# A change to a kernel

A Trainium2 kernel in Tile. Each change is traced through the code before it is run; then its result is given, and at the end why.

## The inputs

From the reference program:

~~~python
D_MODEL = 1024
BATCH = 1
SEQ = 1024
DEPTH = 1
RMS_EPS = 1e-6
SSD_D_INNER = 2 * D_MODEL
SSD_HEADDIM = 64
SSD_N_HEADS = SSD_D_INNER // SSD_HEADDIM
SSD_N_GROUPS = 4
SSD_D_STATE = 128
SSD_CONV = 4
SSD_CHUNK = 128
SSD_CONV_DIM = SSD_D_INNER + 2 * SSD_N_GROUPS * SSD_D_STATE
MLSTM_N_HEADS = 4
MLSTM_D_V = 2 * D_MODEL
MLSTM_D_QK = D_MODEL
MLSTM_HEAD_V = MLSTM_D_V // MLSTM_N_HEADS
MLSTM_HEAD_QK = MLSTM_D_QK // MLSTM_N_HEADS
MLSTM_CONV = 4
MLSTM_CHUNK = 128
D_FF = -(-(8 * D_MODEL) // (3 * 256)) * 256
IN_SPLITS = (SSD_D_INNER,
             SSD_CONV_DIM,
             SSD_N_HEADS,
             2 * MLSTM_D_QK,
             MLSTM_D_V,
             MLSTM_D_V,
             2 * MLSTM_N_HEADS,
             2 * D_MODEL)
D_IN_PROJ = sum(IN_SPLITS)
kernel_name = "hybrid_ssd_mlstm_gated_adaln_block"
_first_inputs = setup_inputs
_narrow_inputs = setup_inputs
~~~

The reference program's inputs, by name, type and shape:

~~~text
x: float32 [1, 1024, 1024]
c: float32 [1, 1024]
w_ada: float32 [1, 1024, 6144]
b_ada: float32 [1, 6144]
w_in: float32 [1, 1024, 13352]
ssd_conv_w: float32 [1, 4, 3072]
ssd_conv_b: float32 [1, 3072]
ssd_dt_bias: float32 [1, 32]
ssd_a_log: float32 [1, 32]
ssd_d: float32 [1, 32]
ssd_norm_w: float32 [1, 2048]
mlstm_conv_w: float32 [1, 4, 2048]
mlstm_conv_b: float32 [1, 2048]
mlstm_if_bias: float32 [1, 8]
mlstm_norm_w: float32 [1, 2048]
w_branch_ssd: float32 [1, 2048, 1024]
w_branch_mlstm: float32 [1, 2048, 1024]
w_out: float32 [1, 1024, 1024]
w_ffn_in: float32 [1, 1024, 5632]
w_ffn_out: float32 [1, 2816, 1024]
final_norm_w: float32 [1024]
~~~

## The kernel

This version passes the check below. Parts that the changes do not touch are left out, as marked.

~~~python
from contextlib import ExitStack
from itertools import chain
import concourse.bass as bass
import concourse.tile as tile
from concourse import mybir
from concourse.masks import make_identity
from concourse._compat import with_exitstack
F32 = mybir.dt.float32
F32R = mybir.dt.float32r
AF = mybir.ActivationFunctionType
ALU = mybir.AluOpType
ADD, SUB, MUL, MAX, MIN = ALU.add, ALU.subtract, ALU.mult, ALU.max, ALU.min
P = 128
S = 1024
D = 1024
KD = 8
NCH = 8
L = 128
FF = 2816
NFF = FF // P
EPS = 1e-6
# ... lines 22 to 28 stand in the diff
OFF_Q, OFF_K, OFF_V, OFF_O, OFF_IF, OFF_G = 5152, 6176, 7200, 9248, 11296, 11304
@with_exitstack
def hybrid_layer(ctx: ExitStack, tc: tile.TileContext, a: dict, out: bass.AP, dbg=None):
    nc = tc.nc
    V, A, G, T, Q = nc.vector, nc.scalar, nc.gpsimd, nc.tensor, nc.sync
    x_in = a["x"][0]
# ... lines 35 to 41 stand in the diff
    def mm_bank():
        return pm.tile([P, 512], F32, name="mm")
    def sc_bank():
        return pc.tile([P, 512], F32, name="sc")
# ... lines 46 to 52 stand in the diff
        return slice(hf * 512, hf * 512 + 512)
    acs_d = tc.dram_tile([32, S], F32, name="acs_d")
    ea_d = tc.dram_tile([32, S], F32, name="ea_d")
    md_d = tc.dram_tile([NCH, 4, 2, L], F32, name="md_d")
    sp_d = tc.dram_tile([2, 4, NCH], F32, name="sp_d")
    y_d = [tc.dram_tile([512, S], F32, name=f"y_d{i}") for i in range(4)]
    u_d = [tc.dram_tile([512, S], F32, name=f"u_d{i}") for i in range(4)]
    tg_d = tc.dram_tile([4096, S], F32, name="tg_d")
    gr_d = tc.dram_tile([2, D], F32, name="gr_d")
    x1_d = tc.dram_tile([S, D], F32, name="x1_d")
# ... lines 63 to 70 left out
    G.affine_select(out=mask01, in_=mask01, pattern=[[1, P]], compare_op=ALU.is_ge, fill=0.0, base=0, channel_multiplier=-1)
    maskn = cp.tile([P, P], F32, name="maskn")
    V.memset(maskn, 0.0)
    G.affine_select(out=maskn, in_=maskn, pattern=[[1, P]], compare_op=ALU.is_ge, fill=-1e30, base=0, channel_multiplier=-1)
    pk0, pk1, pk2 = (cp.tile([P, n], F32, name=f"pk{n}") for n in (56, 120, 112))
    def pack(dst, rows):
        pr = raw_tile()
        r0 = 0
        for src, n in rows:
            Q.dma_start(pr[r0:r0 + n, 0:P], src)
            r0 += n
        ps = sc_bank()
        T.transpose(ps[:, :r0], pr[:r0, 0:P], ident[:r0, :r0])
        V.tensor_copy(dst, ps[:, :r0])
# ... lines 85 to 88 left out
    cact = cp.tile([P, KD], F32, name="cact")
    cth = cp.tile([P, KD], F32, name="cth")
    A.activation(cth, pk0[:, 48:56], AF.Tanh, scale=0.5)
    V.scalar_tensor_tensor(cact, cth, 1.0, pk0[:, 48:56], ADD, MUL)
    V.tensor_scalar(cact, cact, 0.5, None, MUL)
    def split(raw):
        wh = wp.tile([P, 1024], F32R, name="wh", bufs=NWH)
        wl = wp.tile([P, 1024], F32R, name="wl", bufs=NWL)
        A.copy(wh, raw)
        V.tensor_tensor(wl, raw, f(wh), SUB)
        return wh, wl
    def k8(t):
        return t.rearrange("p (k n) -> p k n", n=P)
    def wload(src):
        raw = raw_tile()
# ... lines 104 to 115 stand in the diff
        Q.dma_start(k8(raw), w_ada[:, i * D + k * P:i * D + (k + 1) * P].rearrange("(k p) n -> p k n", p=P))
        if w:
            G.tensor_tensor(k8(raw), k8(raw), cact.unsqueeze(2).broadcast_to([P, KD, P]), MUL)
        else:
            for q in range(KD):
                A.activation(k8(raw)[:, q], k8(raw)[:, q], AF.Copy, scale=cact[:, q:q + 1])
        red = tz_tile("red")[:, 0:P]
        V.tensor_reduce(red, raw.rearrange("p (k n) -> p n k", n=P), mybir.AxisListType.X, ADD)
        ps = sc_bank()
        T.matmul(ps[:, 0:1], lhsT=red, rhs=ones[:, 0:1], start=True, stop=True)
        V.scalar_tensor_tensor(mod[:, w, k:k + 1], ps[:, 0:1], plus, b_ada[:, i * 8 + k:i * 8 + k + 1], ADD, ADD)
    def mod_steps(i, finish, slot):
        for hf in range(2):
            acc = ap.tile([P, 512], F32, name="acc", bufs=1)
            for k2 in range(KD // 2):
                raw = raw_tile().rearrange("p (k n) -> p k n", k=2)
                Q.dma_start(raw, w_ada[k2 * 256:(k2 + 1) * 256, i * D + hf * 512:i * D + hf * 512 + 512].rearrange("(k p) n -> p k n", p=P))
                for k in (0, 1):
                    if k2 + k == 0:
                        V.tensor_scalar(acc, raw[:, 0], cact[:, 0:1], None, MUL)
                    else:
                        V.scalar_tensor_tensor(acc, raw[:, k], cact[:, 2 * k2 + k:2 * k2 + k + 1], acc, MUL, ADD)
# ... lines 138 to 140 left out
    def mod_cols(acc, i, hf, w):
        ps = mm_bank()
        for j in range(4):
            T.matmul(ps[:, j:j + 1], lhsT=acc[:, j * P:(j + 1) * P], rhs=ones[:, 0:1], start=True, stop=True)
        V.scalar_tensor_tensor(mod[:, w, 4 * hf:4 * hf + 4], ps[:, :4], float(w - 2), b_ada[:, i * 8 + 4 * hf:i * 8 + 4 * hf + 4], ADD, ADD)
    def mod_row(acc, i, hf, w):
        row = tz_tile("mrow")[0:1]
        Q.dma_start(row, a["b_ada"][:, i * D + hf * 512:i * D + hf * 512 + 512])
        ps = mm_bank()
        T.matmul(ps[0:1, :], lhsT=ones[:, 0:1], rhs=acc, start=True, stop=True)
        V.tensor_tensor(row, ps[0:1, :], row, ADD)
        Q.dma_start(gr_d[w:w + 1, halves(hf)], row)
    def rms_scale(dst, ss, n):
        V.tensor_scalar(dst, ss, 1.0 / n, EPS, MUL, ADD)
        G.tensor_tensor(dst, dst, mhalf[:, :dst.shape[1]], ALU.pow)
    def to_feat(src, bank, k, w, b, hf):
        for t in range(4):
            T.transpose(bank[:, t * P:(t + 1) * P], src[t][:, k * P:(k + 1) * P], ident)
        A.activation(hf, bank, AF.Identity, scale=mod[:, w, k:k + 1], bias=mod[:, b, k:k + 1])
    def pair_of(hf, hh, hl, e=V):
        V.tensor_copy(hh, hf)
# ... lines 162 to 170 stand in the diff
    NG = 40
    raw = raw_tile()
    for c0, src, n in ((0, OFF_DT, 32), (32, OFF_IF, 8)):
        Q.dma_start(k8(raw)[:, :, c0:c0 + n], w_in[:, src:src + n].rearrange("(k p) n -> p k n", p=P))
    wgh = ap.tile([P, KD, NG], F32R, name="wgh", tag="t2b", bufs=2)
    wgl = ap.tile([P, KD, NG], F32R, name="wgl", tag="t2b", bufs=2)
    V.tensor_copy(wgh, k8(raw)[:, :, 0:NG])
    V.tensor_tensor(wgl, k8(raw)[:, :, 0:NG], f(wgh), SUB)
# ... lines 179 to 181 left out
    ss = cp.tile([P, 8], F32, name="ss")
    rs = cp.tile([P, 8], F32, name="rs")
    xt = []
    for t in range(8):
        xx = xf("xx")
        Q.dma_start(xx, x_in[t * P:(t + 1) * P, :])
        junk = crt("junk")
        A.activation(junk, xx, AF.Square, accum_out=ss[:, t:t + 1])
        rms_scale(rs[:, t:t + 1], ss[:, t:t + 1], D)
# ... lines 191 to 195 left out
    for k in range(KD):
# ... lines 197 to 201 left out
        for hf in range(2):
            fx = sc4("hf")[:, 0:512]
            to_feat(xt[4 * hf:4 * hf + 4], mm_bank(), k, 1, 0, fx)
            pair_of(fx, hh[:, halves(hf)], hl[:, halves(hf)], (V, G)[hf])
        for ps, (wh, wl), m in ((psg, wg, NG), (psb, wB, P)):
            for hf in range(2):
                for n, (ww, xx) in enumerate(((wh, hh), (wh, hl), (wl, hh))):
                    T.matmul(ps[:m, hf], lhsT=ww[:, k, :m], rhs=xx[:, halves(hf)], start=k == 0 and n == 0, stop=k == KD - 1 and n == 2)
# ... lines 210 to 216 left out
    cb_s = pk1[:, 96:120]
    cw_m = pk2[:, 0:64].rearrange("p (k t) -> p k t", k=4)
    cb_m = pk2[:, 64:80]
    nw_s = pk2[:, 80:96]
    nw_m = pk2[:, 96:112]
    dskip = cp.tile([P, 16], F32, name="dskip")
    db = raw_tile()[:, 0:32]
    Q.dma_start(db, a["ssd_d"].broadcast_to([P, 32]))
# ... lines 225 to 231 stand in the diff
            ps = mm_bank()
            n = 0
            for k in range(KD):
                hh, hl = hT[k]
                for ww, xx in ((wh, hh), (wh, hl), (wl, hh)):
                    T.matmul(ps, lhsT=ww[:, k, :], rhs=xx[:, halves(hf)], start=n == 0, stop=n == 23)
                    n += 1
            epi(hf, ps)
        next(later, None)
    def conv_tile(col, cw, cb, ti, pre=None):
        dst = xf("xf")
        cr = crt("cr")
        def epi(hf, ps):
            A.copy(cr[:, halves(hf)], ps)
            A.activation(dst[:, halves(hf)], ps, AF.Identity, scale=cw[:, 3, ti:ti + 1], bias=cb[:, ti:ti + 1])
        if pre is None:
# ... lines 248 to 251 left out
        for sh in (1, 2, 3):
            V.scalar_tensor_tensor(dst[:, sh:], cr[:, :S - sh], cw[:, 3 - sh, ti:ti + 1], dst[:, sh:], MUL, ADD)
        A.activation(cr, dst, AF.Tanh)
        V.scalar_tensor_tensor(dst, cr, 1.0, dst, ADD, MUL)
        return dst
    def gate_tile(j):
        def epi(hf, ps):
            tg = tz_tile("tz")
            A.activation(tg, ps, AF.Tanh, scale=0.5)
# ... lines 261 to 266 stand in the diff
        return ap.tile([P, NCH, NG], F32, name=name, tag=tag, bufs=NXF if tag == "xf" else 2)
    bias = cp.tile([NG, 1], F32, name="bias")
    Q.dma_start(bias[0:32], a["ssd_dt_bias"].rearrange("o h -> h o"))
    Q.dma_start(bias[32:40], a["mlstm_if_bias"].rearrange("o h -> h o"))
    fac = cp.tile([P, NG], F32, name="fac")
    Q.dma_start(fac[:, 0:32], a["ssd_a_log"].broadcast_to([P, 32]))
    A.activation(fac[:, 0:32], fac[:, 0:32], AF.Exp)
    V.memset(fac[:, 32:NG], 1.0)
    V.tensor_scalar(fac, fac, -1.0, None, MUL)
    g0 = sc4("g0")[0:NG]
    A.activation(g0, psg[:NG].rearrange("p two n -> p (two n)"), AF.Identity, bias=bias)
    ps = sc_bank()
    for c in range(NCH):
        T.transpose(ps[:, c * 64:c * 64 + NG], chv(g0)[:, c, :], ident[:NG, :NG])
    gt, e0, z0, q0 = g320("xf", "gt"), g320("t2c", "e0"), g320("t2c", "z0"), g320("xf", "q0")
# ... lines 282 to 285 left out
    A.activation(e0, gt, AF.Abs)
    A.activation(e0, e0, AF.Exp, scale=-1.0)
# ... lines 288 to 301 left out
    T.matmul(pcum, lhsT=mask01, rhs=flat(e0), start=True, stop=True)
    T.matmul(ptot, lhsT=ones, rhs=flat(e0), start=True, stop=True)
# ... lines 304 to 313 left out
    arow, erow = (ap.tile([P, 1024], F32, name=n, tag="t4", bufs=2)[0:32] for n in ("arow", "erow"))
# ... lines 315 to 328 left out
    mloc, mnew, min_, spr, gm, gl = (sm[:, i, :] for i in range(6))
# ... lines 330 to 355 left out
    A.activation(em_t, em_t, AF.Exp, scale=-1.0)
# ... lines 357 to 361 left out
    def ssd_bc(g):
        b = conv_tile(OFF_B + P * g, cw_s, cb_s, 16 + g, pre=psb if g == 0 else None)
        cc = conv_tile(OFF_C + P * g, cw_s, cb_s, 20 + g)
        cbm, bt = xf("cbm"), xf("bt")
        for q in range(2):
            ps = sc_bank()
            for c in range(4):
                sl = slice((4 * q + c) * L, (4 * q + c + 1) * L)
# ... lines 370 to 373 left out
            for c in range(4):
                sl = slice((4 * q + c) * L, (4 * q + c + 1) * L)
# ... lines 376 to 378 left out
    def ssd_pair(g, j, grp):
        cc, cbm, bt = grp
        r = 4 * g + j
        h0 = 2 * r
# ... lines 383 to 411 left out
        st = sc4("st")
# ... lines 413 to 418 left out
        for q in range(2):
# ... lines 420 to 424 left out
            for c in range(c0, 4):
                ch = 4 * q + c
                T.matmul(yy[:, 1, c * L:(c + 1) * L], lhsT=st[:, (ch - 1) * L:ch * L], rhs=cc[:, ch * L:(ch + 1) * L], start=True, stop=True)
            lo, hi = q * 512 + c0 * L, (q + 1) * 512
            V.tensor_tensor(Y[:, lo:hi], yy[:, 1, c0 * L:512], ebs[q][:, c0 * L:512], MUL)
            V.tensor_tensor(Y[:, lo:hi], yy[:, 0, c0 * L:512], Y[:, lo:hi], ADD)
            if q == 0:
                A.copy(Y[:, 0:L], yy[:, 0, 0:L])
        V.scalar_tensor_tensor(Y, xs, dskip[:, r:r + 1], Y, MUL, ADD)
        if r not in ZLATE:
            z_gate(r, Y)
        else:
            Q.dma_start(u_d[g][j * P:(j + 1) * P, :], Y)
    def z_gate(r, Y=None):
        dst = u_d[r // 4][(r % 4) * P:(r % 4 + 1) * P, :]
        if Y is None:
            Y = ld("Yz")
            Q.dma_start(Y, dst)
        def epi(hf, ps):
            sl = halves(hf)
            tz = tz_tile("tz")
            A.activation(tz, ps, AF.Tanh, scale=0.5)
# ... lines 447 to 452 stand in the diff
        else:
            for q in range(2):
                sq = tz_tile("sq")
                A.activation(sq, Y[:, halves(q)], AF.Square)
                G.tensor_tensor(sqacc[:, halves(q)], sqacc[:, halves(q)], sq, ADD)
    def ml_q(h):
        return [conv_tile(OFF_Q + 256 * h + P * j, cw_m, cb_m, 2 * h + j) for j in range(2)]
    def ml_k(h):
        return [conv_tile(OFF_K + 256 * h + P * j, cw_m, cb_m, 8 + 2 * h + j) for j in range(2)]
    def ml_v(h):
        vt = [xf("vt") for _ in range(4)]
        for u in range(2):
            col = OFF_V + 512 * h + 256 * u
            ws = []
            for kh in range(2):
                raw = raw_tile()
                Q.dma_start(raw.rearrange("p (k n) -> p k n", n=256), w_in[kh * 512:kh * 512 + 512, col:col + 256].rearrange("(k p) n -> p k n", p=P))
                ws.append([w.rearrange("p (k n) -> p k n", n=256) for w in split(raw)])
            for i in range(4):
                ps = mm_bank().rearrange("p (c n) -> p c n", c=2)
                for c in range(2):
                    sl = slice((2 * i + c) * L, (2 * i + c + 1) * L)
                    lo, hi = (0, 1, 2, 3), (4, 5, 6, 7)
                    if i + c == 0:
                        order = ((0, 0, lo), (1, 0, lo), (0, 1, lo), (0, 0, hi), (1, 0, hi), (0, 1, hi))
                    else:
                        order = ((0, 1, lo), (0, 1, hi), (0, 0, lo), (1, 0, lo), (0, 0, hi), (1, 0, hi))
                    ops = [(x_, w_, k) for x_, w_, ks in order for k in ks]
                    for n, (x_, w_, k) in enumerate(ops):
                        T.matmul(ps[:, c], lhsT=hT[k][x_][:, sl], rhs=ws[k // 4][w_][:, k % 4], start=n == 0, stop=n == 23)
# ... lines 483 to 488 stand in the diff
        V.memset(f(vhl[:, 0, 512:514]), 1.0)
        V.memset(f(vhl[:, 1, 512:514]), 0.0)
    VC = ((0, 256), (256, 514))
    def ml_scan(h, q, k, v):
        C = ap.tile([P, 2, 514], F32, name="C")
        CH = CL = None
        for c in range(NCH):
            sl = slice(c * L, (c + 1) * L)
            md = ap.tile([P, 2, L], F32, name="md", bufs=2)
            Q.dma_start(md, md_d[c, h, :, :].unsqueeze(0).broadcast_to([P, 2, L]))
            sps = sc_bank()
            for j in range(2):
                T.matmul(sps[:, 0:L], lhsT=k[j][:, sl], rhs=q[j][:, sl], start=j == 0, stop=j == 1)
            Dm = ap.tile([P, L], F32, name="Dm", tag="t05", bufs=2)
            V.scalar_tensor_tensor(Dm, md[:, 0, :], lib_t[:, c, h:h + 1], maskn, ADD, MIN)
# ... lines 504 to 507 left out
            V.tensor_tensor(sc[:, 1], Dm, f(sc[:, 0]), SUB)
            vps = v[c // 2][:, halves(c % 2)]
# ... lines 510 to 530 left out
            if c < NCH - 1:
# ... lines 532 to 534 left out
                kw = ap.tile([P, 2, 256], F32R, name="kw", tag="t2c", bufs=2)
# ... lines 536 to 539 left out
                for j in range(2):
                    cps = n2_bank()
                    js = slice(j * P, (j + 1) * P)
# ... lines 543 to 564 left out
            A.activation(ht.rearrange("p (i n) -> p i n", i=2), num[:, :, 0:256], AF.Copy, scale=sm4[:, 4:5])
            hps = sc_bank()
            for j in range(4):
                T.transpose(hps[:, j * P:(j + 1) * P], ht[:, j * P:(j + 1) * P], ident)
            if c % 2 == 0:
                yb = sc4("yb").rearrange("p (j l) -> p j l", j=4)
            A.copy(yb[:, :, (c % 2) * L:(c % 2 + 1) * L], hps.rearrange("p (j l) -> p j l", l=L))
            if c % 2 == 1:
                G.dma_start(y_d[h].rearrange("(j p) l -> p j l", p=P)[:, :, (c - 1) * L:(c + 1) * L], yb)
    gates = list(range(32))
    def gp(n):
        for _ in range(n):
            if gates:
                gate_tile(gates.pop(0))
    grp = ssd_bc(0)
    gp(2)
    for g in range(4):
        for j in range(4):
            ssd_pair(g, j, grp)
            if j == 1:
# ... lines 585 to 590 stand in the diff
        rb = sqacc
        ps = mm_bank()
        for c in range(8):
            T.matmul(ps[:, c:c + 1], lhsT=sqacc[:, c * P:(c + 1) * P], rhs=ones[:, 0:1], start=True, stop=True)
        V.tensor_scalar(rcol, ps[:, 0:8], 0.25 / 2048.0, EPS, MUL, ADD)
        G.tensor_tensor(rcol, rcol, mhalf, ALU.pow)
        V.tensor_scalar(rcol, rcol, 0.25, None, MUL)
        for c4 in range(2):
            ps = mm_bank()
            for c in range(4):
                dg = ap.tile([P, P], F32, name="dg", tag="t05", bufs=2)
                V.tensor_scalar(dg, ident, rcol[:, c4 * 4 + c:c4 * 4 + c + 1], None, MUL)
                T.matmul(ps[:, c * P:(c + 1) * P], lhsT=ones, rhs=dg, start=True, stop=True)
            A.copy(rb[:, c4 * 512:c4 * 512 + 512], ps)
        return rb
    zl = list(ZLATE)
    for h in range(4):
        ml_scan(h, q, k, v)
        if h < 3:
            q = ml_q(h + 1)
        for _ in range(GZ[h]):
            z_gate(zl.pop(0))
        if not zl:
            gp(GP[h] - NLAST)
            rb = ssd_rms()
        else:
# ... lines 617 to 817 stand in the diff
def kernel(**inputs):
    import numpy as _np
    import concourse.bacc as _bacc
    from concourse.bass_utils import run_bass_kernel_spmd as _run
    nc = _bacc.Bacc("TRN2", target_bir_lowering=False, num_devices=1)
    arrays, aps = {}, {}
    for name in _INS:
        v = _np.ascontiguousarray(inputs[name])
        arrays[f"in_{name}_dram"] = v
        aps[name] = nc.dram_tensor(f"in_{name}_dram", v.shape, mybir.dt.from_np(v.dtype), kind="ExternalInput").ap()
    out = nc.dram_tensor("out_0_dram", (1, S, D), F32, kind="ExternalOutput").ap()
# ... lines 829 to 832 left out
~~~

## The check

Each version is built for the chip and then run in the instruction-level simulator with its race detector on. The run must end, and the outputs must be finite and agree with the reference within bounds. A version can fail by a data race, a semaphore race, a deadlock, NaN or inf, wrong values, a read of memory that it has not written, or a refusal by the build. The simulator fills memory that was never written with NaN and refuses most reads of bytes that still belong to an earlier tile. Tile gives a tile its slot at its first write; tiles of one tag take their slots in the order in which the code first writes them, while other ready work may be reordered; a deadlock over slots is found when the kernel is built.

## Change 1, to the kernel above

~~~diff
--- before.py
+++ after.py
@@ -22,7 +22,6 @@
 NXF, NCR, NSC, NLD, NRAW, NWH, NWL = 10, 2, 2, 2, 2, 3, 2
 GP = (10, 9, 6, 5)
 NLAST = 3
-NB1 = 13
 ZLATE = (1, 2, 3, 5, 6, 11, 13, 14, 15)
 GZ = (3, 0, 1, 5)
 OFF_Z, OFF_X, OFF_B, OFF_C, OFF_DT = 0, 2048, 4096, 4608, 5120
@@ -35,7 +34,9 @@
     w_in = a["w_in"][0]
     w_ada = a["w_ada"][0]
     cp = ctx.enter_context(tc.tile_pool(name="const", bufs=1))
-    wp = ctx.enter_context(tc.tile_pool(name="weights", bufs=2))
+    ctxW = ExitStack()
+    wp = ctxW.enter_context(tc.tile_pool(name="weights", bufs=2))
+    wr = ctxW.enter_context(tc.tile_pool(name="raw", bufs=2, side="right"))
     pm = ctx.enter_context(tc.tile_pool(name="ps_mm", bufs=2, space=bass.MemoryType.PSUM))
     pc = ctx.enter_context(tc.tile_pool(name="ps_sc", bufs=2, space=bass.MemoryType.PSUM))
     pn = ctx.enter_context(tc.tile_pool(name="ps_n2", bufs=2, space=bass.MemoryType.PSUM))
@@ -46,7 +47,7 @@
     def n2_bank():
         return pn.tile([P, 2, 512], F32, name="n2")
     def raw_tile():
-        return wp.tile([P, 1024], F32, name="raw", bufs=NRAW)
+        return wr.tile([P, 1024], F32, name="raw", bufs=NRAW)
     def f(ap):
         return ap.bitcast(F32)
     def halves(hf):
@@ -104,12 +105,39 @@
         Q.dma_start(k8(raw), src.rearrange("(k p) n -> p k n", p=P))
         wh, wl = split(raw)
         return k8(wh), k8(wl)
-    def wrow(src, gate=None):
+    def wrow(src):
         raw = raw_tile()
         Q.dma_start(raw, src)
-        if gate is not None:
-            G.tensor_tensor(raw, raw, gate, MUL)
         return split(raw)
+    FA = {"A11": 0, "A12": 1, "A22": 2, "S2": 3, "S3": 4, "S4": 5, "S1": 6}
+    fac_d = {n: tc.dram_tile([kk, 7, P, 2, 512], F32, name=f"fac_{n}") for n, kk in (("ssd", 8), ("ml", 8), ("out", 4), ("ffn", 11))}
+    def prep_steps(name, w_d, rawf, pairf):
+        fd = fac_d[name]
+        n = fd.shape[0]
+        def put(r, kk, p0, cnt):
+            wh, wl = pairf()
+            m = cnt * 512
+            A.copy(wh[:, 0:m], r[:, 0:m])
+            V.tensor_tensor(wl[:, 0:m], r[:, 0:m], f(wh[:, 0:m]), SUB)
+            for t, w in enumerate((wh, wl)):
+                G.dma_start(fd[kk, p0:p0 + cnt, :, t, :].rearrange("f p n -> p f n"), f(w[:, 0:m]).rearrange("p (f n) -> p f n", n=512))
+        for kk in range(n):
+            r0, r1 = rawf(), rawf()
+            Q.dma_start(r0, w_d[kk * P:(kk + 1) * P, :])
+            Q.dma_start(r1, w_d[(kk + n) * P:(kk + n + 1) * P, :])
+            put(r0, kk, FA["A11"], 1)
+            yield
+            put(r1, kk, FA["A12"], 2)
+            a11, a21, a12, a22 = r0[:, 0:512], r0[:, 512:], r1[:, 0:512], r1[:, 512:]
+            V.tensor_tensor(a22, a21, a22, ADD)
+            V.tensor_tensor(a21, a11, a21, SUB)
+            V.tensor_tensor(a11, a22, a11, SUB)
+            V.tensor_tensor(a12, a12, a11, SUB)
+            yield
+            put(r0, kk, FA["S2"], 2)
+            yield
+            put(r1, kk, FA["S4"], 2)
+            yield
     mod = cp.tile([P, 4, KD], F32, name="mod")
     def mod_slice(i, w, plus, k):
         raw = raw_tile() if w else ap.tile([P, 1024], F32, name="modraw", tag="t4", bufs=2)
@@ -162,9 +190,10 @@
         e.tensor_tensor(hl, hf, f(hh), SUB)
     ctxA, ctxB = ExitStack(), ExitStack()
     hp = ctxA.enter_context(tc.tile_pool(name="hT", bufs=1))
+    tzp = ctxA.enter_context(tc.tile_pool(name="tz", bufs=2, side="right"))
     ap = ctxB.enter_context(tc.tile_pool(name="phA", bufs=1, side="right"))
     def tz_tile(name):
-        return hp.tile([P, 512], F32, name=name, tag="tz", bufs=2)
+        return tzp.tile([P, 512], F32, name=name, tag="tz", bufs=2)
     def tagged(tag, bufs):
         return lambda name: ap.tile([P, 1024], F32, name=name, tag=tag, bufs=bufs)
     xf, crt, sc4, ld = tagged("xf", NXF), tagged("cr", NCR), tagged("sc4", NSC), tagged("ld", NLD)
@@ -225,7 +254,7 @@
     dbv = db.rearrange("p (j two) -> p j two", two=2)
     V.tensor_copy(dskip[0:64], dbv[0:64, :, 0])
     V.tensor_copy(dskip[64:128], dbv[64:128, :, 1])
-    later = iter(())
+    later, preps = iter(()), iter(())
     def gemm(src, epi, w=None):
         wh, wl = w if w is not None else wload(src)
         for hf in range(2):
@@ -261,6 +290,8 @@
             G.dma_start(tg_d[j * P:(j + 1) * P, halves(hf)], tg)
         col = OFF_G + j * P if j < 16 else OFF_O + (j - 16) * P
         gemm(w_in[:, col:col + P], epi)
+        for _ in range(2):
+            next(preps, None)
     def chv(t):
         return t.rearrange("p (c l) -> p c l", l=L)
     def g320(tag, name):
@@ -447,6 +478,8 @@
             V.scalar_tensor_tensor(tz, tz, 1.0, ps, ADD, MUL)
             G.tensor_tensor(Y[:, sl], Y[:, sl], tz, MUL)
         gemm(w_in[:, OFF_Z + r * P:OFF_Z + (r + 1) * P], epi)
+        for _ in range(2):
+            next(preps, None)
         Q.dma_start(dst, Y)
         if r == 0:
             A.activation(sqacc, Y, AF.Square)
@@ -483,6 +516,8 @@
                 A.copy(vt[i].rearrange("p (c n) -> p c n", c=2)[:, :, u * 256:u * 256 + 256], ps)
                 if i % 2:
                     next(later, None)
+                else:
+                    next(preps, None)
         return vt
     vhls = [ap.tile([P, 2, 514], F32R, name=f"vhl{i}") for i in range(2)]
     for vhl in vhls:
@@ -585,6 +620,10 @@
                 nxt = ssd_bc(g + 1) if g < 3 else None
         grp = nxt
     later = chain(mod_steps(2, mod_row, 0), mod_steps(3, mod_cols, 2), mod_steps(4, mod_cols, 3), mod_steps(5, mod_row, 1))
+    def phase_a_pair():
+        return [ap.tile([P, 1024], F32R, name=n, tag="cr", bufs=NCR) for n in ("fh", "fl")]
+    preps = chain(*(prep_steps(n, w, lambda: ld("fr"), phase_a_pair) for n, w in
+                    (("ssd", a["w_branch_ssd"][0]), ("ml", a["w_branch_mlstm"][0]), ("out", a["w_out"][0]))))
     q, k, v = ml_q(0), ml_k(0), ml_v(0)
     def ssd_rms():
         rcol = cp.tile([P, 8], F32, name="rcol")
@@ -617,201 +656,402 @@
             gp(GP[h])
         if h < 3:
             k, v = ml_k(h + 1), ml_v(h + 1)
-    for _ in later:
+    for _ in chain(later, preps):
         pass
     ctxB.close()
-    bp = ctx.enter_context(tc.tile_pool(name="phB", bufs=1, side="right", reuse_waits="tile"))
     gp(32)
     ctxA.close()
-    b2 = ctx.enter_context(tc.tile_pool(name="phC", bufs=1, reuse_waits="tile"))
-    def pair(name, tag, bufs):
-        return bp.tile([P, 2, 512], F32R, name=name, tag=tag, bufs=bufs)
-    def full(name, tag, bufs):
-        return bp.tile([P, 1024], F32, name=name, tag=tag, bufs=bufs)
-    def small(name, tag="m2", bufs=4):
-        return bp.tile([P, 512], F32, name=name, tag=tag, bufs=bufs)
-    def act_pair(name, j):
-        if j < NB1:
-            return pair(name, "b1", NB1)
-        return b2.tile([P, 2, 512], F32R, name=name, tag="b2", bufs=NFF - NB1)
-    def h2_tile(name, dt=F32R):
-        return b2.tile([P, 2, 512], dt, name=name, tag="h2", bufs=KD)
-    gb = [None]
-    def gate_row(i):
-        gb[0] = full("gb", "gb", 1)
-        Q.dma_start(gb[0], gr_d[i:i + 1, :].broadcast_to([P, D]))
-    ssb = bp.tile([P, 2, 4, 8], F32, name="ssb")
-    def kouter(nk, load, mm):
-        for k in range(nk - 2):
-            w = load(k)
-            for i in range(8):
-                mm(i, w, k == 0, False)
-        w2 = [load(nk - 2), load(nk - 1)]
-        for i in range(8):
-            mm(i, w2[0], False, False)
-            mm(i, w2[1], False, True)
-    def residual(yt, ss, src, bk, ahead=None):
-        for nh in range(2):
-            ns = halves(nh)
-            sq = small("xr")
-            if ahead is None:
-                xr = sq
-                Q.dma_start(xr, src[:, ns])
+    def pool(stack, name, side=None):
+        kw = {"side": side} if side else {}
+        return stack.enter_context(tc.tile_pool(name=name, bufs=1, reuse_waits="tile", **kw))
+    half = [None]
+    def n2_half():
+        if half[0] is None:
+            half[0] = n2_bank()
+            return half[0][:, 0, :]
+        b, half[0] = half[0][:, 1, :], None
+        return b
+    def banks4(odd):
+        return [n2_half() for _ in range(4)] if odd else [mm_bank(), mm_bank(), sc_bank(), sc_bank()]
+    def split_pair(t, pl, name, tag, bufs):
+        m = pl.tile([P, 2, 512], F32R, name=name, tag=tag, bufs=bufs)
+        A.copy(m[:, 0], t)
+        V.tensor_tensor(m[:, 1], t, f(m[:, 0]), SUB)
+        return m
+    L_, H_ = halves(0), halves(1)
+    def strassen(name, b0, b1, order, sink, wq, nw, tq, nt, tmp, rows=False, odd=0):
+        fd = fac_d[name]
+        n = fd.shape[0]
+        B0, B1 = {}, {}
+        def t0(k):
+            if k not in B0:
+                B0[k] = b0(k)
+            return B0[k]
+        def t1(k):
+            if k not in B1:
+                B1[k] = b1(k)
+            return B1[k]
+        def tok(p, k):
+            if p == 6:
+                t2 = tmp()
+                V.tensor_tensor(t2, t1(k)[:, H_], t0(k)[:, L_], SUB)
+                m = split_pair(t2, tq, "tf", "tf", nt)
+                V.tensor_tensor(t1(k)[:, L_], t1(k)[:, L_], t2, SUB)
+                return m
+            src = {1: lambda: t0(k)[:, L_], 2: lambda: t1(k)[:, L_], 3: lambda: t1(k)[:, H_], 4: lambda: t1(k)[:, L_],
+                   5: lambda: t0(k)[:, L_], 7: lambda: t0(k)[:, H_]}[p]()
+            m = split_pair(src, tq, "tf", "tf", nt)
+            if p == 2:
+                x = t0(k)
+                V.tensor_tensor(x[:, L_], x[:, H_], x[:, L_], SUB)
+                V.tensor_tensor(x[:, H_], t1(k)[:, H_], x[:, H_], SUB)
+            return m
+        wf = {1: "A11", 2: "A12", 3: "S4", 4: "A22", 5: "S1", 6: "S2", 7: "S3"}
+        for q, p in enumerate(order):
+            bk = banks4((q + odd) % 2)
+            def operands(k):
+                w = wq.tile([P, 2, 512], F32R, name="wf", tag="wf", bufs=nw)
+                Q.dma_start(f(w), fd[k, FA[wf[p]]])
+                return w, tok(p, k)
+            def mm(i, k, wt):
+                w, t = wt
+                sl = slice(i * P, (i + 1) * P)
+                st, mv = (t, w) if rows else (w, t)
+                for m, (x, y) in enumerate(((0, 0), (0, 1), (1, 0)) if not rows else ((0, 0), (1, 0), (0, 1))):
+                    T.matmul(bk[i], lhsT=st[:, x, sl], rhs=mv[:, y], start=k == 0 and m == 0, stop=k == n - 1 and m == 2)
+            for k in range(n - 2):
+                wt = operands(k)
+                for i in range(4):
+                    mm(i, k, wt)
+            w2 = [operands(n - 2), operands(n - 1)]
+            for i in range(4):
+                mm(i, n - 2, w2[0])
+                mm(i, n - 1, w2[1])
+                sink(p, i, bk[i])
+    def sink_of(ut, tmp, final):
+        U, U3 = {}, {}
+        def sink(p, i, bank):
+            if p == 1:
+                U[i] = ut()
+                A.copy(U[i], bank)
+            elif p == 2:
+                c = tmp()
+                V.tensor_tensor(c, bank, U[i], ADD)
+                final(0, 0, i, c)
+            elif p == 6:
+                V.tensor_tensor(U[i], bank, U[i], ADD)
+            elif p == 7:
+                U3[i] = ut()
+                V.tensor_tensor(U3[i], bank, U[i], ADD)
+            elif p == 5:
+                c = tmp()
+                V.tensor_tensor(c, bank, U3[i], ADD)
+                V.tensor_tensor(U[i], bank, U[i], ADD)
+                final(1, 1, i, c)
+            elif p == 4:
+                V.tensor_tensor(U3[i], bank, U3[i], ADD)
+                final(1, 0, i, U3[i])
             else:
-                xr = ahead[:, ns]
-            V.tensor_tensor(yt[:, ns], bk[nh], xr, ADD)
-            A.activation(sq, yt[:, ns], AF.Square, scale=1.0 / 32.0, accum_out=ss[:, nh:nh + 1])
+                V.tensor_tensor(U[i], bank, U[i], ADD)
+                final(0, 1, i, U[i])
+        return sink
+    ORDER = (1, 2, 6, 7, 5, 4, 3)
+    ctxU, ctxD = ExitStack(), ExitStack()
+    um = pool(ctxU, "merge", "right")
+    wq, tq = pool(ctxD, "wring"), pool(ctxD, "tring")
+    pb1, pb0 = pool(ctxD, "b1"), pool(ctxD, "b0")
+    sg = pool(ctxD, "gates", "right")
+    def ut():
+        return um.tile([P, 512], F32, name="u", tag="u", bufs=8)
+    def ctmp():
+        return sg.tile([P, 512], F32, name="c", tag="c", bufs=2)
+    def gate_load(j, hf):
+        tg = sg.tile([P, 512], F32, name="tgl", tag="tgl", bufs=3)
+        Q.dma_start(tg, tg_d[j * P:(j + 1) * P, halves(hf)])
+        return tg
+    def token_tile(pl, src, k, nw, g0=None):
+        t = pl.tile([P, 1024], F32, name="bt", tag="bt", bufs=8)
+        Q.dma_start(t, src[k // 4][(k % 4) * P:(k % 4 + 1) * P, :])
+        if g0 is not None:
+            og = sg.tile([P, 1024], F32, name="og", tag="og", bufs=1)
+            Q.dma_start(og, tg_d[(g0 + k) * P:(g0 + k + 1) * P, :])
+            V.scalar_tensor_tensor(t, og, 1.0, t, ADD, MUL)
+        A.activation(t, t, AF.Copy, scale=nw[:, k:k + 1])
+        return t
+    am = [um.tile([P, 1024], F32, name="am", tag="am", bufs=8) for _ in range(8)]
+    def final_ssd(ci, tj, i, c):
+        j = 4 * ci + i
+        tg = gate_load(j, tj)
+        V.scalar_tensor_tensor(tg, tg, 1.0, rb[:, halves(tj)], ADD, MUL)
+        V.tensor_tensor(am[j][:, halves(tj)], c, tg, MUL)
+    def final_ml(ci, tj, i, c):
+        j = 4 * ci + i
+        m = am[j][:, halves(tj)]
+        V.scalar_tensor_tensor(c, gate_load(8 + j, tj), 1.0, c, ADD, MUL)
+        V.scalar_tensor_tensor(m, c, 0.5, m, MUL, ADD)
+    strassen("ssd", lambda k: token_tile(pb0, u_d, k, nw_s), lambda k: token_tile(pb1, u_d, k + 8, nw_s),
+             ORDER, sink_of(ut, ctmp, final_ssd), wq, 6, tq, 5, ctmp)
+    strassen("ml", lambda k: token_tile(pb0, y_d, k, nw_m, 16), lambda k: token_tile(pb1, y_d, k + 8, nw_m, 16),
+             ORDER, sink_of(ut, ctmp, final_ml), wq, 6, tq, 5, ctmp, odd=1)
+    ctxD.close()
+    ctxH, ctxP, ctxO = ExitStack(), ExitStack(), ExitStack()
+    hlo = pool(ctxH, "h0")
+    bp = pool(ctxP, "rows")
+    wq, tq = pool(ctxO, "wring"), pool(ctxO, "tring")
+    po = pool(ctxO, "osc", "right")
+    def gate_row(pl, i):
+        g = pl.tile([P, D], F32, name="gb", tag="gb", bufs=1)
+        Q.dma_start(g, gr_d[i:i + 1, :].broadcast_to([P, D]))
+        return g
+    def xr_tile(pl, name="xr", bufs=4):
+        return pl.tile([P, 512], F32, name=name, tag="xr", bufs=bufs)
+    def rows_in(pl, src, t, ci, bufs=4):
+        xr = xr_tile(pl, "xr", bufs)
+        Q.dma_start(xr, src[t * P:(t + 1) * P, halves(ci)])
+        return xr
+    def half_square(pl, yt, ss, ci, bufs=4):
+        A.activation(xr_tile(pl, "sq", bufs), yt[:, halves(ci)], AF.Square, scale=1.0 / 32.0, accum_out=ss[:, ci:ci + 1])
+    def row_rms(ss):
         G.tensor_scalar(ss[:, 2:3], ss[:, 0:1], ss[:, 1:2], EPS, ADD, ADD)
         G.tensor_tensor(ss[:, 3:4], ss[:, 2:3], mhalf[:, 0:1], ALU.pow)
-    def banks8():
-        r = [mm_bank(), mm_bank(), sc_bank(), sc_bank()]
+    g1 = gate_row(po, 0)
+    ssb = [bp.tile([P, 4, 8], F32, name=f"ssb{i}") for i in range(2)]
+    x1 = [[None] * 4, [None] * 4]
+    U, U3, R = {}, {}, {}
+    def x1_done(tj, i):
+        t, ss, xt_ = 4 * tj + i, ssb[tj][:, i], x1[tj][i]
+        row_rms(ss)
+        Q.dma_start(x1_d[t * P:(t + 1) * P, :], xt_)
+        V.tensor_scalar(xt_, xt_, ss[:, 3:4], None, MUL)
+    def fold(u, i, ci):
+        V.tensor_tensor(u, u, g1[:, halves(ci)], MUL)
+        V.tensor_tensor(u, u, rows_in(po, x_in, 4 + i, ci), ADD)
+    def x1_part(tj, i, ci, c, u):
+        if x1[tj][i] is None:
+            x1[tj][i] = bp.tile([P, 1024], F32, name="x1t", tag="x1t", bufs=4)
+        V.tensor_tensor(c, c, g1[:, halves(ci)], MUL)
+        V.tensor_tensor(x1[tj][i][:, halves(ci)], c, u, ADD)
+        half_square(po, x1[tj][i], ssb[tj][:, i], ci)
+    def out_sink(p, i, bank):
+        if p == 1:
+            U[i] = ut()
+            A.copy(U[i], bank)
+        elif p == 3:
+            R[i] = po.tile([P, 512], F32, name="r", tag="r", bufs=4)
+            A.copy(R[i], bank)
+        elif p == 2:
+            c = xr_tile(po, "c")
+            V.tensor_tensor(c, bank, U[i], ADD)
+            x1_part(0, i, 0, c, rows_in(po, x_in, i, 0))
+        elif p == 6:
+            V.tensor_tensor(U[i], bank, U[i], ADD)
+        elif p == 7:
+            U3[i] = ut()
+            V.tensor_tensor(U3[i], bank, U[i], ADD)
+            V.tensor_tensor(R[i], R[i], U[i], ADD)
+            fold(R[i], i, 0)
+        elif p == 4:
+            c = xr_tile(po, "c")
+            V.tensor_tensor(c, bank, U3[i], ADD)
+            x1_part(0, i, 1, c, rows_in(po, x_in, i, 1))
+            x1_done(0, i)
+            fold(U3[i], i, 1)
+        else:
+            for ci, u in enumerate((R[i], U3[i])):
+                c = xr_tile(po, "c")
+                x = x1[1][i]
+                if x is None:
+                    x = x1[1][i] = bp.tile([P, 1024], F32, name="x1t", tag="x1t", bufs=4)
+                V.tensor_tensor(c, bank, g1[:, halves(ci)], MUL)
+                V.tensor_tensor(x[:, halves(ci)], c, u, ADD)
+                half_square(po, x, ssb[1][:, i], ci)
+            x1_done(1, i)
+    strassen("out", lambda k: am[k], lambda k: am[4 + k], (1, 3, 2, 6, 7, 4, 5), out_sink, wq, 6, tq, 4,
+             lambda: xr_tile(po, "t2"), rows=True, odd=0)
+    ctxO.close()
+    ctxU.close()
+    def fx(name, tag, bufs):
+        return bp.tile([P, 512], F32, name=name, tag=tag, bufs=bufs)
+    def feat(tj, k):
+        t = fx("f", "f", 2)
+        to_feat(x1[tj], sc_bank() if tj else n2_half(), k, 3, 2, t)
+        return t
+    ctxF = ExitStack()
+    hhi = pool(ctxF, "h2", "right")
+    ps_ = pool(ctxF, "sw", "right")
+    e0 = pool(ctxF, "e0", "right")
+    e1 = [None]
+    act_d = tc.dram_tile([FF, S], F32, name="act_d")
+    w1 = a["w_ffn_in"][0]
+    def wcols(o, j, rawf):
+        raw = rawf()
+        Q.dma_start(k8(raw), w1[:, o + j * P:o + (j + 1) * P].rearrange("(k p) n -> p k n", p=P))
+        return raw
+    def product(bank, w, b, ks=range(4)):
+        wh, wl = (z.rearrange("p (k n) -> p k n", n=P) for z in w)
+        for k in ks:
+            for n, (ww, r_) in enumerate(((wh, 0), (wh, 1), (wl, 0))):
+                T.matmul(bank, lhsT=ww[:, k, :], rhs=b[k][:, r_], start=k == 0 and n == 0, stop=k == 3 and n == 2)
+        return bank
+    turn = [0]
+    def any_bank():
+        turn[0] += 1
+        return (mm_bank, sc_bank, n2_half, n2_half)[turn[0] % 4]()
+    def htile(name, j):
+        if j % 3 < 2:
+            return e0.tile([P, 512], F32, name=name, tag="hd", bufs=4)
+        return e1[0].tile([P, 512], F32, name=name, tag="hd", bufs=2)
+    def etile(name):
+        return e1[0].tile([P, 512], F32, name=name, tag="e", bufs=5)
+    def head(j):
+        gh, gl = split(wcols(0, j, raw_tile))
+        u1, v = htile("u1", j), htile("v", j)
+        A.copy(u1, product(any_bank(), (gh[:, L_], gl[:, L_]), h0[0:4]))
+        V.tensor_tensor(v, product(any_bank(), (gh[:, H_], gl[:, H_]), h0[4:8]), u1, ADD)
+        tg = e0.tile([P, 512], F32, name="tg", tag="htg", bufs=1)
+        A.activation(tg, v, AF.Tanh, scale=0.5)
+        V.scalar_tensor_tensor(v, tg, 1.0, v, ADD, MUL)
+        return u1, v
+    def wsums(j, rawf):
+        rg, ru = wcols(0, j, rawf), wcols(FF, j, rawf)
+        a11, a12, a21, a22 = rg[:, L_], rg[:, H_], ru[:, L_], ru[:, H_]
+        s1 = ps_.tile([P, 512], F32, name="s1", tag="s1", bufs=1)
+        G.tensor_tensor(s1, a21, a22, ADD)
+        G.tensor_tensor(a21, a11, a21, SUB)
+        G.tensor_tensor(a11, s1, a11, SUB)
+        G.tensor_tensor(a12, a12, a11, SUB)
+        return a11, a21, s1, a22, a12
+    def wpair(s):
+        m = split_pair(s, ps_, "sw", "sw", 5)
+        return m[:, 0], m[:, 1]
+    h0 = [split_pair(feat(0, k), hlo, "h0", "h0", KD) for k in range(KD)]
+    w5 = [wpair(z) for z in wsums(0, raw_tile)]
+    heads = [head(0), head(1)]
+    tf = {n: [] for n in ("t2", "t3", "t1", "t4", "b22")}
+    for k in range(4):
+        b12, b22, b11, b21, d = feat(1, k), feat(1, k + 4), fx("b11", "fb", 2), fx("b21", "fb", 2), fx("d", "fd", 1)
+        G.tensor_tensor(b11, f(h0[k][:, 0]), f(h0[k][:, 1]), ADD)
+        G.tensor_tensor(b21, f(h0[k + 4][:, 0]), f(h0[k + 4][:, 1]), ADD)
+        def put(n, t):
+            tf[n].append(split_pair(t, hhi, n, "h2", 20))
+        V.tensor_tensor(b11, b12, b11, SUB)
+        V.tensor_tensor(d, b22, b11, SUB)
+        put("t2", d)
+        V.tensor_tensor(b12, b22, b12, SUB)
+        put("t3", b12)
+        put("t1", b11)
+        V.tensor_tensor(b21, b21, d, SUB)
+        put("t4", b21)
+        put("b22", b22)
+    ctxP.close()
+    e1[0] = pool(ctxH, "e1")
+    def rw_tile():
+        return e1[0].tile([P, 1024], F32, name="rw", tag="rw", bufs=3)
+    preps = prep_steps("ffn", a["w_ffn_out"][0], raw_tile, lambda: [wp.tile([P, 1024], F32R, name=n, bufs=b) for n, b in (("wh", NWH), ("wl", NWL))])
+    for j in range(NFF):
+        u1, v = heads.pop(0)
+        nxt = iter(wsums(j + 1, rw_tile)) if j + 1 < NFF else iter(())
+        five = list(zip(w5, (tf[n] for n in ("t2", "t3", "t1", "t4", "b22"))))
+        w5 = []
+        if j == 0:
+            bk = [n2_half() for _ in range(4)] + [mm_bank()]
+            for k in range(4):
+                for bank, (w, b) in zip(bk, five):
+                    product(bank, w, b, (k,))
+        for p in range(5):
+            ps = bk[p] if j == 0 else product(any_bank(), *five[p])
+            for z in nxt:
+                w5.append(wpair(z))
+                break
+            if p == 0:
+                V.tensor_tensor(u1, ps, u1, ADD)
+            elif p == 1:
+                u3 = etile("u3")
+                V.tensor_tensor(u3, ps, u1, ADD)
+            elif p == 2:
+                up = etile("up")
+                V.tensor_tensor(up, ps, u3, ADD)
+                V.tensor_tensor(u1, ps, u1, ADD)
+            elif p == 3:
+                V.tensor_tensor(u3, ps, u3, ADD)
+                V.scalar_tensor_tensor(v, v, 0.5, u3, MUL, MUL)
+                G.dma_start(act_d[j * P:(j + 1) * P, L_], v)
+            else:
+                V.tensor_tensor(u1, ps, u1, ADD)
+                tg = etile("tg")
+                A.activation(tg, u1, AF.Tanh, scale=0.5)
+                V.scalar_tensor_tensor(u1, tg, 1.0, u1, ADD, MUL)
+                V.scalar_tensor_tensor(u1, u1, 0.5, up, MUL, MUL)
+                G.dma_start(act_d[j * P:(j + 1) * P, H_], u1)
+        if j + 2 < NFF:
+            heads.append(head(j + 2))
         for _ in range(2):
-            n2 = n2_bank()
-            r += [n2[:, 0, :], n2[:, 1, :]]
-        return r
-    def branch(src_d, nw, w_d, hf, g0=None):
-        sl = halves(hf)
-        bk = banks8()
-        def load(k):
-            uk = small("uk", "uk", 2)
-            Q.dma_start(uk, src_d[k // 4][(k % 4) * P:(k % 4 + 1) * P, sl])
-            if g0 is not None:
-                tg = gate_load(g0 + k, hf, "og", 1)
-                V.scalar_tensor_tensor(uk, tg, 1.0, uk, ADD, MUL)
-            us = pair("us", "m4", 4)
-            A.activation(us[:, 0], uk, AF.Copy, scale=nw[:, k:k + 1])
-            V.scalar_tensor_tensor(us[:, 1], uk, nw[:, k:k + 1], f(us[:, 0]), MUL, SUB)
-            return us, wrow(w_d[k * P:(k + 1) * P, :])
-        def mm(j, w, first, last):
-            us, (wh, wl) = w
-            js = slice(j * P, (j + 1) * P)
-            for n, (l_, r_) in enumerate(((wh, 0), (wh, 1), (wl, 0))):
-                T.matmul(bk[j], lhsT=l_[:, js], rhs=us[:, r_], start=first and n == 0, stop=last and n == 2)
-        kouter(16, load, mm)
-        return bk
-    def gate_load(j, hf, *tag):
-        tg = small("tgl", *tag)
-        Q.dma_start(tg, tg_d[j * P:(j + 1) * P, halves(hf)])
-        return tg
-    def half_merge(hf, bk=None):
-        sl = halves(hf)
-        if bk is None:
-            bk = branch(u_d[0:4], nw_s, a["w_branch_ssd"][0], hf)
-        am = []
-        for j in range(8):
-            tg = gate_load(j, hf)
-            t = f(act_pair("am", j))[:, 0]
-            V.scalar_tensor_tensor(t, tg, 1.0, bk[j], ADD, MUL)
-            G.tensor_tensor(t, t, rb[:, sl], MUL)
-            am.append(t)
-        bk = branch(y_d, nw_m, a["w_branch_mlstm"][0], hf, 16)
-        mg = []
-        for j in range(8):
-            tg = gate_load(8 + j, hf)
-            V.scalar_tensor_tensor(tg, tg, 1.0, bk[j], ADD, MUL)
-            V.scalar_tensor_tensor(tg, tg, 0.5, am[j], MUL, ADD)
-            m = act_pair("mg", NB1 + j)
-            A.copy(m[:, 0], tg)
-            G.tensor_tensor(m[:, 1], tg, f(m[:, 0]), SUB)
-            mg.append(m)
-        return mg
-    def tokgemm(src, w_d, gate=None):
-        bk = banks8()
-        def mm(i, w, first, last):
-            at, (wh, wl) = w
-            tt, nh = i // 2, i % 2
-            for n, (l_, r_) in enumerate(((0, wh), (0, wl), (1, wh))):
-                T.matmul(bk[i], lhsT=at[:, l_, tt * P:(tt + 1) * P], rhs=r_[:, halves(nh)], start=first and n == 0, stop=last and n == 2)
-        kouter(len(src), lambda k: (src[k], wrow(w_d[k * P:(k + 1) * P, :], gate)), mm)
-        return bk
-    def half_out(hf, mg):
-        gate_row(0)
-        bk = tokgemm(mg, a["w_out"][0], gb[0])
-        x1 = []
-        for tt in range(4):
-            t = hf * 4 + tt
-            ts_ = slice(t * P, (t + 1) * P)
-            x1t = full("x1t", "x1t", 4)
-            ss = ssb[:, 0, tt]
-            residual(x1t, ss, x_in[ts_, :], bk[2 * tt:2 * tt + 2])
-            Q.dma_start(x1_d[ts_, :], x1t)
-            V.tensor_scalar(x1t, x1t, ss[:, 3:4], None, MUL)
-            x1.append(x1t)
-        return x1
-    def half_feat(x1):
-        fx = []
-        for k in range(KD):
-            if k % 2 == 0:
-                t = f(pair("hf2", "m4", 4))
-            to_feat(x1, sc_bank(), k, 3, 2, t[:, k % 2])
-            fx.append(t[:, k % 2])
-        return fx
-    def half_pair(fx):
-        h2 = []
-        for k in range(KD):
-            t = h2_tile("h2")
-            pair_of(fx[k], t[:, 0], t[:, 1])
-            h2.append(t)
-        return h2
-    w1 = a["w_ffn_in"][0]
-    def ffn1(h2):
-        act = []
-        for j in range(NFF):
-            res = []
-            for o in (0, FF):
-                wh, wl = wload(w1[:, o + j * P:o + (j + 1) * P])
-                ps = mm_bank()
-                for k in range(KD):
-                    for n, (ww, r_) in enumerate(((wh, 0), (wh, 1), (wl, 0))):
-                        T.matmul(ps, lhsT=ww[:, k, :], rhs=h2[k][:, r_], start=k == 0 and n == 0, stop=k == KD - 1 and n == 2)
-                res.append(ps)
-            th = small("th2")
-            A.activation(th, res[0], AF.Tanh, scale=0.5)
-            V.scalar_tensor_tensor(th, th, 1.0, res[0], ADD, MUL)
-            V.scalar_tensor_tensor(th, th, 0.5, res[1], MUL, MUL)
-            at = act_pair("act", j)
-            A.copy(at[:, 0], th)
-            G.tensor_tensor(at[:, 1], th, f(at[:, 0]), SUB)
-            act.append(at)
-        return act
-    def ffn2(hf, act):
-        gate_row(1)
-        fw = [small("fw"), small("fw")]
-        for nh in range(2):
-            Q.dma_start(fw[nh], a["final_norm_w"][halves(nh)].unsqueeze(0).broadcast_to([P, 512]))
-        ahead = [None] * 4
-        if hf == 1:
-            ahead = [h2_tile("x2", F32).rearrange("p two n -> p (two n)") for _ in range(4)]
-            for tt in range(4):
-                Q.dma_start(ahead[tt], x1_d[(4 + tt) * P:(5 + tt) * P, :])
-        bk = tokgemm(act, a["w_ffn_out"][0], gb[0])
-        for tt in range(4):
-            t = hf * 4 + tt
-            ts_ = slice(t * P, (t + 1) * P)
-            yt = full("yt", "x1t", 4)
-            ss = ssb[:, 1, tt]
-            residual(yt, ss, x1_d[ts_, :], bk[2 * tt:2 * tt + 2], ahead[tt])
-            for nh in range(2):
-                ns = halves(nh)
-                if nh and t < 7:
-                    G.tensor_tensor(yt[:, ns], yt[:, ns], fw[nh], MUL)
-                    A.activation(yt[:, ns], yt[:, ns], AF.Copy, scale=ss[:, 3:4])
-                else:
-                    V.scalar_tensor_tensor(yt[:, ns], yt[:, ns], ss[:, 3:4], fw[nh], MUL, MUL)
-                Q.dma_start(out[0, ts_, ns], yt[:, ns])
-    mg = half_merge(0)
-    x1a = half_out(0, mg)
-    bk = branch(u_d[0:4], nw_s, a["w_branch_ssd"][0], 1)
-    fx = half_feat(x1a)
-    h2 = half_pair(fx)
-    mg = half_merge(1, bk)
-    x1b = half_out(1, mg)
-    fx = half_feat(x1b)
-    act = ffn1(h2)
-    h2 = half_pair(fx)
-    ffn2(0, act)
-    act = ffn1(h2)
-    ffn2(1, act)
+            next(preps, None)
+    for _ in preps:
+        pass
+    ctxF.close()
+    ctxH.close()
+    ctxW.close()
+    wq, tq = pool(ctx, "wring"), pool(ctx, "tring")
+    pb1, pb0 = pool(ctx, "b1"), pool(ctx, "b0")
+    po = pool(ctx, "fin", "right")
+    g2 = gate_row(po, 1)
+    fw = po.tile([P, D], F32, name="fw")
+    Q.dma_start(fw, a["final_norm_w"].unsqueeze(0).broadcast_to([P, D]))
+    ssf = [po.tile([P, 4, 8], F32, name=f"ssf{i}") for i in range(2)]
+    yts = [po.tile([P, 1024], F32, name="yt", tag="yt", bufs=8) for _ in range(8)]
+    V2, V3 = {}, {}
+    def ut2():
+        return po.tile([P, 512], F32, name="u", tag="u", bufs=8)
+    def act_tile(pl, k):
+        t = pl.tile([P, 1024], F32, name="bt", tag="bt", bufs=11)
+        Q.dma_start(t, act_d[k * P:(k + 1) * P, :])
+        return t
+    def y_part(tj, i, ci, c, u):
+        yt = yts[4 * tj + i]
+        V.tensor_tensor(c, c, g2[:, halves(ci)], MUL)
+        V.tensor_tensor(yt[:, halves(ci)], c, u, ADD)
+        half_square(po, yt, ssf[tj][:, i], ci)
+    def y_done(tj, i):
+        yt, ss, t = yts[4 * tj + i], ssf[tj][:, i], 4 * tj + i
+        row_rms(ss)
+        for ci in range(2):
+            ns = halves(ci)
+            V.scalar_tensor_tensor(yt[:, ns], yt[:, ns], ss[:, 3:4], fw[:, ns], MUL, MUL)
+            Q.dma_start(out[0, t * P:(t + 1) * P, ns], yt[:, ns])
+    def ffn_sink(p, i, bank):
+        if p == 1:
+            V2[i] = ut2()
+            A.copy(V2[i], bank)
+        elif p == 2:
+            c = xr_tile(po, "c")
+            V.tensor_tensor(c, bank, V2[i], ADD)
+            y_part(0, i, 0, c, rows_in(po, x1_d, i, 0))
+        elif p == 6:
+            V.tensor_tensor(V2[i], bank, V2[i], ADD)
+        elif p == 7:
+            V3[i] = ut2()
+            V.tensor_tensor(V3[i], bank, V2[i], ADD)
+        elif p == 5:
+            c = xr_tile(po, "c")
+            V.tensor_tensor(c, bank, V3[i], ADD)
+            V.tensor_tensor(V2[i], bank, V2[i], ADD)
+            y_part(1, i, 1, c, rows_in(po, x1_d, 4 + i, 1))
+            V.tensor_tensor(V2[i], V2[i], g2[:, L_], MUL)
+            V.tensor_tensor(V2[i], V2[i], rows_in(po, x1_d, 4 + i, 0), ADD)
+        elif p == 4:
+            V.tensor_tensor(V3[i], bank, V3[i], ADD)
+            y_part(0, i, 1, V3[i], rows_in(po, x1_d, i, 1))
+            y_done(0, i)
+        else:
+            c = xr_tile(po, "c")
+            yt = yts[4 + i]
+            V.tensor_tensor(c, bank, g2[:, L_], MUL)
+            V.tensor_tensor(yt[:, L_], c, V2[i], ADD)
+            half_square(po, yt, ssf[1][:, i], 0)
+            y_done(1, i)
+    strassen("ffn", lambda k: act_tile(pb0, k), lambda k: act_tile(pb1, k + 11), ORDER, ffn_sink, wq, 5, tq, 6,
+             lambda: xr_tile(po, "t2"), rows=True, odd=0)
 _INS = ["x", "c", "w_ada", "b_ada", "w_in", "ssd_conv_w", "ssd_conv_b", "ssd_dt_bias", "ssd_a_log", "ssd_d", "ssd_norm_w",
         "mlstm_conv_w", "mlstm_conv_b", "mlstm_if_bias", "mlstm_norm_w", "w_branch_ssd", "w_branch_mlstm", "w_out",
         "w_ffn_in", "w_ffn_out", "final_norm_w"]
~~~

### Trace

1. Hunks in order.
 - Constants: `NB1` goes.
 - Pools: `wp` moves to `ctxW`. `raw` moves to a new right-side pool `wr`, still `bufs=NRAW`.
 - `wrow` loses its gate. `prep_steps` writes seven split factors per K block into `fac_d`.
 - `tz` moves from `hp` to a right-side pool.
 - `preps` is stepped in `gate_tile`, `z_gate` and `ml_v`, and drained with `later`. In phase A it uses tags `ld` and `cr`.
 - Phases B and C are replaced by `strassen` for the ssd, ml, out and ffn weights, a streamed first FFN (`head`, `wsums`, five products), and a DRAM round trip through `act_d`.

2. Factor algebra. `r0` holds A11|A21 and `r1` holds A12|A22. After the four `V.tensor_tensor` lines, a22 = A21+A22 = S1, a21 = A11-A21 = S3, a11 = S1-A11 = S2 and a12 = A12-S2 = S4. `put(r0, kk, FA["S2"], 2)` fills indices 3 and 4 (S2, S3). `put(r1, kk, FA["S4"], 2)` fills 5 and 6 (S4, S1). This matches `FA`.

3. Product algebra, order 1,2,6,7,5,4,3.
 - At p=2, x[L] becomes B12-B11 = T1 and x[H] becomes B22-B12 = T3, after p=1 has split B11.
 - At p=6, t2 = B22-T1 = T2, and t1[L] becomes B21-T2, a negated T4.
 - C21 = U3+P4 is then the right sign. The sink forms C11 = P1+P2, C22 = U3+P5 and C12 = P1+P6+P5+P3.
 - `out_sink` keeps P3 in R, adds U2 at p=7, and adds P5 last, which is equivalent.
 - With `rows=True` the terms are hi·hi, lo·hi and hi·lo. The values close.

4. Pool nesting.
 - Left: const, weights, hT; then wring, tring, b1, b0; then h0, rows, wring, tring; then h0, e1.
 - Right: raw, tz, phA; then raw, merge, gates; then raw, merge, osc; then raw, h2, sw, e0.
 - Every close pops from the top of its side, so the nesting closes.
 - Space with printed pools only: merge 48K, wring 24K, tring 20K, b1 and b0 64K, gates 14K, weights 20K, raw 8K, which is 198K. The Trainium skill gives about 208K usable. Some `const` tiles are in omitted lines, so the total cannot be formed exactly.

5. Tag `x1t`, `bufs=4`. Eight tiles are written. The fifth is written by the p=5 sink, before the code reaches `feat(0, k)`, the last reader of the first four. Is that a cycle?
 - `feat(0, k)` needs `x1[0]`, finished at p=4, plus an `n2` half, an `f` slot and an `h0` slot.
 - p=4 is q=5, so it used n2 banks; p=5 is q=6 and holds mm and sc banks.
 - None of those tags has a first write standing behind `x1[1]`. The feature work can therefore run early and release the slots. It closes by reordering.

6. Tag `ld`, `bufs=2`, in phase A. `prep_steps` keeps `r0` and `r1` across yields, and `z_gate` takes `Y = ld("Yz")`. If both slots hold factor rows, `Yz` waits for the later steps. Those steps write only `fh`, `fl` under tag `cr`. A `conv_tile` before them takes its `cr` from its own matmuls and never waits on `Yz`. The steps can run ahead of `Yz`, so this closes.

7. First FFN, heads. `htile` for j = 0 and 1 uses `e0`, so `e1[0]` being None does no harm; j=2 comes after `e1[0] = pool(ctxH, "e1")`. The `hd` tag in `e0` has 4 slots for two heads. `wsums(0, raw_tile)` takes two raw slots, released by the five `wpair` splits. Later `wsums` use the separate `rw` tag with 3 slots. These close.

8. The ffn factor steps share more. They are built as `prep_steps("ffn", ..., raw_tile, lambda: [wp.tile(..., name=n, bufs=b) for n, b in (("wh", NWH), ("wl", NWL))])`. The list `10, 2, 2, 2, 2, 3, 2` gives NRAW=2, NWH=3, NWL=2. `head(j)` also uses these tags: `gh, gl = split(wcols(0, j, raw_tile))`, and `split` writes `wh`, `wl` in the same pool `wp`. Neither call passes a tag; `mm_bank` likewise relies on `name` alone for its two-slot ring, so equal names share slots.

9. Trips of the loop, with raw slots a and b.
 - j=0: `head(2)` uses one raw tile and releases it after its split. The first `next(preps)` loads `r0` and `r1`, taking a and b, and puts A11. The second puts A12/A22 and overwrites both tiles with S1..S4. Both stay live: `put(r0, ..., "S2")` and `put(r1, ..., "S4")` are still to come.
 - j=1: `heads.append(head(j + 2))`, that is `head(3)`, is written before the two `next(preps)` calls. Its `Q.dma_start(k8(raw), ...)` is the first write of a third live raw tile on two slots. It needs `r0` or `r1` released.

10. Can the factor steps run ahead, as in step 6? Release of `r0` needs `A.copy(wh[:, 0:m], r[:, 0:m])` of `put(r0, ..., "S2")`, the first write of a `wh` tile. In code order the preceding `wh` tile is that of `head(3)`, first written by `A.copy(wh, raw)` from the raw tile that has no slot. Tiles of one tag are first written in code order, so the `put` copy cannot pass it. Release of `r1` needs `put(r1, ..., "S4")`, which stands later still in the same order.
 - Cycle: head(3) raw waits for release of r0 or r1; that waits for the prep `wh`; that stands behind head(3)'s `wh`; that waits for head(3) raw.
 - Three `wh` slots do not help, because order blocks it rather than count. Phase A escaped because `Yz` feeds no `cr` tile.

11. Middle and last trips. Each kk takes four steps, two per j, so 11 blocks fill 22 trips, and every odd j up to 19 repeats the shape with `head(j+2)`. The first is met at j=1, whatever the timing.

12. Remaining places. In the final strassen, `u` has 8 slots for V2 and V3, `yt` 8 for 8 and `bt` 11 for 11 on each side. `xr` has 4, and its tiles `t2`, `c`, row and `sq` are used in order. `act_d` is written in full by 22 trips before the reads. No second fault appears in the printed lines.

13. Weighing. The algebra and nesting hold. Space is close but not shown to overflow. The slot cycle among `raw` and `wh` is certain under the stated tag order, and slot allocation at build time meets it before any value is computed. The forecast is a deadlock found when the kernel is built.

Verdict before the run: it deadlocks (chance of passing: 8 in 100).

### Result

The version deadlocked.

~~~text
DeadlockException: Deadlock detected!
Tile raw_17231 (needed by I-17232, InstDMACopy from kernel.py::888) is waiting for a slot of tag 'raw' (without tag= or offset=, a tile's tag is its name) of pool 'raw' (bufs=2); all of that tag's slots are held by raw_17109, raw_17110.
Tile sw_17376 (needed by I-17377, InstTensorCopy from kernel.py::678) is waiting for a slot of tag 'sw' (without tag= or offset=, a tile's tag is its name) of pool 'sw' (bufs=5); all of that tag's slots are held by sw_17185, sw_17204, sw_17304, sw_17338, sw_17357.
Tile rw_17596 (needed by I-17597, InstDMACopy from kernel.py::888) is waiting for a slot of tag 'rw' (without tag= or offset=, a tile's tag is its name) of pool 'e1' (bufs=3); all of that tag's slots are held by rw_17282, rw_17443, rw_17445.
If the tiles on a line above must be live at the same time, raise bufs= for their tag or give some of them another tag.
  line 1069, in kernel: with tile.TileContext(nc, schedule_with_timeline_sim=True) as tc:
~~~

## Trying a fix

Steps 9 and 10 found this: `raw_17231` is the raw tile of `head(3)`, and `raw_17109` and `raw_17110` are `r0` and `r1`. The `sw` and `rw` lines follow from it. A repair must take later heads off `raw`; `rw` has a third slot for them.

~~~diff
--- before.py
+++ after.py
@@ -905,5 +905,5 @@
         return e1[0].tile([P, 512], F32, name=name, tag="e", bufs=5)
     def head(j):
-        gh, gl = split(wcols(0, j, raw_tile))
+        gh, gl = split(wcols(0, j, rw_tile if j > 1 else raw_tile))
         u1, v = htile("u1", j), htile("v", j)
         A.copy(u1, product(any_bank(), (gh[:, L_], gl[:, L_]), h0[0:4]))
~~~

From `head(2)` on, `raw` serves only the factor steps, so the `wh` of `head(3)` no longer waits for `r0` or `r1`. In code order `wsums` needs two `rw` slots and a head the third; each is freed by earlier-written work. No bytes are added. The risk is a fault in the final product, the tight space beside `const`, or a race that scheduling never reached; passing remains more likely than not. Chance of passing: 66 in 100.

The patched version passed the check.

The run confirms that moving the later heads to `rw` removes the deadlock and that no second fault shows in the check; the patched version was not run on a chip. It cures the fault: a head now shares the three `rw` slots with `wsums`, and the factor steps keep both `raw` slots. "A repair must take later heads off `raw`" is too strong: by the same order argument, running a block's four factor steps between two heads also closes it. That the `sw` and `rw` waits follow is likely, not shown separately.

## Why change 1 failed

The rule is the check's own: tiles of one tag are first written in code order, so a live tile whose release needs a later write of a shared tag cannot be freed before the earlier first writes of that tag. Where one of those earlier writes itself waits for the live tile's slot, neither can go on. Before the change, `wrow` and `wload` took one `raw` tile and split it within the same call. No printed user kept two rows live across a pause while other code drew on both `raw` and `wh`.

On a chip. The build stops while the instructions are being ordered, so no program exists and nothing reaches a chip.

The trace in hindsight. The deciding steps 8 to 10 hold, and the run of the failing version bears them out.

Step 7 closed `rw` and the first `sw` splits taken alone; those tags appear in the message only as likely consequences.

Step 4's space sum left out the `const` tiles, some of which are in omitted lines, and steps 5 and 6 relied on other ready work running ahead. The patched version passes with those lines unchanged, which settles those doubts, as well as the algebra of steps 2 and 3, for the simulator. The trace named no second fault, and none appeared.

To carry over. When a generator that keeps tiles live across `yield` is interleaved with code drawing on the same tags, check at each pause whether the other code needs a held slot, and whether the generator's release needs a tile that comes later in another shared tag's write order than a tile that waits for the held slot.
